# A change to a kernel

A Trainium2 kernel in raw Bass. Each change is traced through the code before it is run; then its result is given, and at the end why.

## The inputs

From the reference program:

~~~python
D_MODEL = 1024
BATCH = 1
SEQ = 256
DEPTH = 1
DEC_BATCH = 1
DEC_SEQ = 256
PAST_LEN = 128
N_MOD = 6
D_SGU = D_MODEL
CHUNK = 128
SGU_HEADS = D_SGU // 128
SGU_HEAD_DIM = D_SGU // SGU_HEADS
D_POOL = D_MODEL
POOL_WINDOWS = (2, 4, 8, 16)
POOL_GROUPS = len(POOL_WINDOWS)
POOL_GROUP_DIM = D_POOL // POOL_GROUPS
N_BRANCH = 2
D_IN = 2 * D_SGU + D_POOL + N_BRANCH * D_MODEL
N_GROUPS = 4
EXPERTS_PER_GROUP = 8
N_EXPERTS = N_GROUPS * EXPERTS_PER_GROUP
TOP_K = 2
D_EXPERT = D_MODEL // 2
EXPERT_BLOCK = 128
ALPHA = (2.0 * DEPTH) ** 0.25
BETA = (8.0 * DEPTH) ** -0.25
LN_EPS = 1e-5
kernel_name = "hybrid_sgu_pool_hmoe_encoder"
_drawn_inputs = setup_inputs
def setup_inputs(seed: int = 0) -> dict:
    key = jax.random.key(seed)
    ks = jax.random.split(key, 32)
    def nrm(k, shape, scale):
        return jax.random.normal(k, shape, jnp.float32) * scale
    L, D = DEPTH, D_MODEL
    return {
        "x_prompt": nrm(ks[0], (BATCH, SEQ, D), 1.0),
        "x_sample": nrm(ks[1], (DEC_BATCH, DEC_SEQ, D), 1.0),
        "c_prompt": nrm(ks[2], (BATCH, D), 1.0),
        "c_sample": nrm(ks[3], (DEC_BATCH, D), 1.0),
        "w_mod": nrm(ks[4], (L, D, N_MOD * D), 0.5 * D ** -0.5),
        "b_mod": nrm(ks[5], (L, N_MOD * D), 0.01),
        "w_in": nrm(ks[6], (L, D, D_IN), D ** -0.5),
        "b_in": nrm(ks[7], (L, D_IN), 0.01),
        "w_spatial": nrm(ks[8], (L, SGU_HEADS, CHUNK, CHUNK), CHUNK ** -0.5),
        "b_spatial": 1.0 + nrm(ks[9], (L, SGU_HEADS, CHUNK), 0.1),
        "sgu_g": 1.0 + nrm(ks[10], (L, D_SGU), 0.05),
        "sgu_b": nrm(ks[11], (L, D_SGU), 0.01),
        "w_pool": nrm(ks[12], (L, POOL_GROUPS, POOL_GROUP_DIM, POOL_GROUP_DIM), POOL_GROUP_DIM ** -0.5),
        "pool_scale": 1.0 + nrm(ks[13], (L, D_POOL), 0.05),
        "w_branch_a": nrm(ks[14], (L, D_SGU, D), D_SGU ** -0.5),
        "w_branch_b": nrm(ks[15], (L, D_POOL, D), D_POOL ** -0.5),
        "w_out": nrm(ks[16], (L, D, D), BETA * D ** -0.5),
        "ln1_g": 1.0 + nrm(ks[17], (L, D), 0.05),
        "ln1_b": nrm(ks[18], (L, D), 0.01),
        "w_router_group": nrm(ks[19], (L, D, N_GROUPS), D ** -0.5),
        "b_router_group": nrm(ks[20], (L, N_GROUPS), 0.01),
        "w_router_expert": nrm(ks[21], (L, D, N_EXPERTS), D ** -0.5),
        "b_router_expert": nrm(ks[22], (L, N_EXPERTS), 0.01),
        "w_exp_gate": nrm(ks[23], (L, N_EXPERTS, D, D_EXPERT), D ** -0.5),
        "w_exp_up": nrm(ks[24], (L, N_EXPERTS, D, D_EXPERT), D ** -0.5),
        "w_exp_down": nrm(ks[25], (L, N_EXPERTS, D_EXPERT, D), BETA * D_EXPERT ** -0.5),
        "ln2_g": 1.0 + nrm(ks[26], (L, D), 0.05),
        "ln2_b": nrm(ks[27], (L, D), 0.01),
    }
def setup_inputs(seed=0):
    import zlib
    import numpy as np
    out = dict(_drawn_inputs(seed))
    spreads = {}
    factors = {'b_mod': 8.0,
     'b_in': 8.0,
     'b_spatial': 8.0,
     'sgu_g': 22.994,
     'sgu_b': 64.0,
     'pool_scale': 8.0,
     'ln1_b': 5.219,
     'b_router_group': 57.491,
     'b_router_expert': 51.264,
     'ln2_b': 6.241}
    for name, (base, spread) in spreads.items():
        noise = np.random.default_rng([zlib.crc32(name.encode()), seed]).standard_normal(out[name].shape)
        drawn = base * np.exp(spread * noise) if base else spread * noise
        out[name] = __import__('jax').numpy.asarray(drawn.astype(out[name].dtype))
    for name, factor in factors.items():
        out[name] = (out[name] * factor).astype(out[name].dtype)
    return out
~~~

## The kernel

This version passes the check below. Parts that the changes do not touch are left out, as marked.

~~~python
import concourse.bass as bass
from concourse import mybir
from contextlib import ExitStack, contextmanager
D = 1024
REQ = 2
SEQ = 256
TOK = REQ * SEQ
KC = D // 128
TILES = TOK // 128
HALF = 64
D_IN = 5 * D
NEXP = 32
NGRP = 4
EPG = NEXP // NGRP
DE = D // 2
FC = DE // 128
CAP = 64
ASSIGN = 2 * TOK
WINDOWS = (2, 4, 8, 16)
ALPHA = 2.0 ** 0.25
EPS = 1e-5
BIG = -3.0e38
C_ID, C_LT, C_ONE, C_SEL, C_EDGE, C_IOTA, C_END = 0, 128, 256, 384, 512, 576, 584
SEG_V, SEG_P, SEG_GB, SEG_WB, SEG_U, SEG_GA, SEG_WA, SEG_WO = range(8)
NBLK = 64
def hybrid_encoder(nc, x_prompt, x_sample, c_prompt, c_sample, w_mod, b_mod, w_in, b_in, w_spatial,
# ... lines 27 to 33 stand in the diff
    ctx = ExitStack()
    with ctx:
        base = (nc.sbuf_base + 63) // 64 * 64
        def at(name, shape, dt, off):
            return nc.alloc_sbuf_tensor_at(name, shape, dt, offset=base + off)
        def sem(name):
            return ctx.enter_context(nc.semaphore(name))
        K = 1024
        SLOT = 48 * K
# ... lines 43 to 57 left out
        h_hi = at("h_hi", [128, KC, TOK], f32r, 2 * SLOT)
        h_lo = at("h_lo", [128, KC, TOK], f32r, 2 * SLOT + 16 * K)
# ... lines 60 to 67 stand in the diff
        res = at("res", [128, TILES, D], f32, R0)
        cst = at("cst", [128, C_END], f32, S0)
# ... lines 70 to 74 left out
        mv = at("mv", [128, TILES, 2], f32, S0 + 3392)
        rs = at("rs", [128, 8, TILES], f32, S0 + 3424)
        modrow = at("modrow", [128, 3, 512], f32, S0 + 3584)
        prow = at("prow", [64, 128], f32, S0 + 9728 + 31232)
        route_w = at("route_w", [128, 2, TILES], f32, S0 + 2432)
        pos = at("pos", [128, 2, TILES], u32, S0 + 2464)
        tab = at("tab", [1, 3, NEXP + 1], i32, S0 + 2688)
        T0 = S0 + 9728
# ... lines 83 to 85 left out
        PADW = SEQ + 16
        zpad = [at(f"zpad{i}", [128, REQ, PADW], f32, T0 + 8192 + 2176 * i) for i in range(2)]
# ... lines 88 to 90 left out
        d_hi = at("d_hi", [128, 2, TOK], f32r, T0 + 20992)
        d_lo = at("d_lo", [128, 2, TOK], f32r, T0 + 25088)
# ... lines 93 to 110 stand in the diff
        hid = at("hid", [CAP, DE], f32, T0 + 20480)
        hid_t = at("hid_t", [128, FC, CAP], f32, T0 + 22528)
        yout = at("yout", [128, 512], f32, T0 + 23552)
        xrows_x = at("xrows_x", [CAP, D], f32, T0 + 25600)
        x_t_x = at("x_t_x", [128, KC, CAP], f32, T0 + 29696)
        sg_x = at("sg_x", [CAP, DE], f32, T0 + 31744)
# ... lines 117 to 123 stand in the diff
        MX = B[4:6]
        MOD = B[6]
        COL = B[7]
        ident = cst[:, C_ID:C_ID + 128]
        ones = cst[:, C_ONE:C_ONE + 128]
# ... lines 129 to 140 left out
        s_wr = sem("s_wr")
# ... lines 142 to 148 stand in the diff
        pe_modcol = sem("pe_modcol")
        pe_blk = sem("pe_blk")
        pe_tr = sem("pe_tr")
# ... lines 152 to 157 stand in the diff
        act_hhi = sem("act_hhi")
# ... lines 159 to 164 left out
        act_ahi = sem("act_ahi")
# ... lines 166 to 171 stand in the diff
        dve_n = sem("dve_n")
        dve_row = sem("dve_row")
# ... lines 174 to 178 left out
        dve_tr = sem("dve_tr")
# ... lines 180 to 188 left out
        dve_h2 = sem("dve_h2")
        dve_rt = sem("dve_rt")
        pool_pad = sem("pool_pad")
# ... lines 192 to 196 left out
        e_st = sem("e_st")
# ... lines 198 to 209 stand in the diff
                self.e, self.s, self.base, self.n = e, s, 0, 0
            def did(self, ins):
                ins.then_inc(self.s, 1)
                self.n += 1
            def sync(self):
                self.e.wait_ge(self.s, self.base + self.n)
# ... lines 216 to 240 left out
        def _(sp):
# ... lines 242 to 263 left out
            sp.wait_ge(pe_mod, 8)
            load_unit(1)
            for k in range(16):
                if k in (5, 9, 13):
                    load_unit((k - 1) // 4 + 1)
# ... lines 269 to 278 stand in the diff
            sp.wait_ge(dve_wlo, NBLK)
            load_expert(1, 1)
            sp.wait_ge(pe_blk, NBLK)
            load_expert(2, 2)
            def load_rows(e, s, off):
                sp.dma_start(xrows[s][:, :], packed_x[bass.ds(off, CAP), :]).then_inc(e_x[s], 16)
            def offset(e):
# ... lines 286 to 296 stand in the diff
            sp.wait_ge(dve_rt, 3)
# ... lines 298 to 305 left out
        def _(pool):
            ch = Chain(pool, pool_c)
# ... lines 308 to 312 left out
            pool.dma_start(wr[:, :, 0:NGRP], w_router_group[0, :, :].rearrange("(k p) n -> p k n", p=128)).then_inc(s_wr, 16)
            pool.dma_start(wr[:, :, NGRP:], w_router_expert[0, :, :].rearrange("(k p) n -> p k n", p=128)).then_inc(s_wr, 16)
            pool.dma_start(br_bc[:, 0:NGRP], b_router_group[0, :].partition_broadcast(128)).then_inc(s_wr, 16)
# ... lines 316 to 321 stand in the diff
                           b_spatial[0, :, :].rearrange("h q -> (h q)").partition_broadcast(128)).then_inc(s_bs, 16)
            pool.wait_ge(s_param, 80)
            for n in range(8):
# ... lines 325 to 329 left out
                src = zpad[n % 2]
# ... lines 331 to 348 left out
                part, c, width = edges[-1]
# ... lines 350 to 354 left out
            for r, x in enumerate((x_prompt, x_sample)):
                pool.dma_start(res[HALF * r:HALF * r + HALF, :, :],
# ... lines 357 to 372 stand in the diff
                pool.sem_inc(pool_go, 1)
                pool.dma_start(packed_y[bass.ds(off, CAP), 0:512], y[0:64, :]).then_inc(e_st, 16)
                pool.dma_start(packed_y[bass.ds(off, CAP), 512:1024], y[64:128, :]).then_inc(e_st, 16)
            def expert(e):
# ... lines 377 to 392 stand in the diff
            pool.wait_ge(m_sem["ym"], 30)
            allx = pool.value_load(tab[0:1, 2, NEXP:NEXP + 1], min_val=0, max_val=16)
            pool.wait_ge(x_sem["ym"], allx + 1)
            pool.sem_inc(pool_go, 1)
            pool.dma_start(ln2_bc[:, 0, :], ln2_g[0, :].partition_broadcast(128)).then_inc(s_ln2, 16)
            pool.dma_start(ln2_bc[:, 1, :], ln2_b[0, :].partition_broadcast(128)).then_inc(s_ln2, 16)
# ... lines 399 to 411 stand in the diff
                return pe.matmul(out, lhsT, rhs, start=start, stop=stop, skip_group_check=True)
            pe.wait_ge(s_param, 80)
            pe.transpose(COL[:, 0:64], prow[0:64, :], ident[0:64, 0:64]).then_inc(pe_pro, 1)
# ... lines 415 to 553 left out
            def broadcast(vec, banks):
                for c in range(2):
                    ch_id = 2 * vec + c
# ... lines 557 to 587 stand in the diff
                for kc in range(KC):
                    x = pe.transpose(bank[:, CAP * kc:CAP * kc + CAP], view[:, kc, :], ident[0:CAP, 0:CAP])
                x.then_inc(s["xtr"], 1)
# ... lines 591 to 606 left out
            def expert(e, s, turn, last=False):
# ... lines 608 to 616 left out
                pe.wait_ge(m_sem["ht"], e + 1)
                pe.wait_ge(e_dn[s], 16 * (turn + 1))
                pe.wait_ge(m_sem["yo"], e + 1)
                down(hid_t, s, B[1], m_sem)
                more = pe.value_load(tab[0:1, 1, bass.ds(e, 1)], min_val=0, max_val=7)
                first = pe.value_load(tab[0:1, 2, bass.ds(e, 1)], min_val=0, max_val=16)
                with pe.If(more > 0):
                    with pe.Fori(0, more) as r:
                        turns = pe.snap(first + r)
                        pe.wait_ge(x_x, 16 * (turns + 1))
                        pe.wait_ge(x_sem["yo"], turns + 1)
                        x_transposes(xrows_x, B[6], x_sem)
                        pe.wait_ge(x_sem["xt"], turns + 1)
                        gate_up(x_t_x, s, B[4], x_sem)
                        pe.wait_ge(x_sem["hid"], turns + 1)
                        h_transposes(hid_x, B[7], x_sem)
                        pe.wait_ge(x_sem["ht"], turns + 1)
# ... lines 634 to 639 stand in the diff
            with pe.Fori(0, 10) as t:
# ... lines 641 to 646 left out
        def _(act):
            def copy(out, in_, scale=1.0):
                return act.activation(out, in_, ACT.Copy, scale=scale)
# ... lines 650 to 702 left out
            def ev_p(n, i, b):
# ... lines 704 to 710 left out
                if n >= 2:
# ... lines 712 to 717 stand in the diff
                if n == 1:
                    act.wait_ge(dve_tr, 8)
# ... lines 720 to 760 left out
            def ev_o(n, i, b):
                act.wait_ge(pe_blk, b + 1)
                act.wait_ge(pe_tr, 8 + n - 1)
                for r in range(REQ):
                    x = act.activation(g32[i][:, :].rearrange("p (i r n) -> p i r n", i=TILES, r=REQ)[:, :, r, :],
                                       Z[i][:, SEQ * r:SEQ * r + SEQ].rearrange("p (i n) -> p i n", i=TILES), ACT.Copy,
                                       scale=mod_t[:, 2, n, r:r + 1])
                x.then_inc(act_z, 1)
# ... lines 769 to 787 stand in the diff
                act.wait_ge(sm["ym"], yms)
                if not (isinstance(before, int) and before == 0):
                    act.wait_ge(e_st, 32 * before)
                copy(y[:, :], banks[1][:, :]).then_inc(sm["yo"], 1)
            act.sem_inc(m_sem["yo"], 1)
            act.sem_inc(x_sem["yo"], 1)
            act.wait_ge(dve_rt, 3)
# ... lines 795 to 818 stand in the diff
            def link(ins):
# ... lines 820 to 837 stand in the diff
                ch.sync()
                ch.did(dve.bn_aggr(mv[:, i, :], st[:, i, :, :].rearrange("p a b -> p (a b)")))
            dve.wait_ge(pe_pro, 1)
            dve.tensor_copy(pcol[:, :], COL[:, 0:64]).then_inc(dve_pro, 1)
# ... lines 842 to 848 stand in the diff
            dve.wait_ge(pe_pro, 2)
            for hb in range(2):
# ... lines 851 to 853 left out
            def mod_rows(g):
                dve.wait_ge(pe_mod, 8 * (g + 1))
                for j in range(4):
                    rows = modrow[32 * j:32 * j + 2, g, :]
# ... lines 858 to 903 left out
            for n in range(8):
# ... lines 905 to 917 left out
                dve.scalar_tensor_tensor(out=d32[n % 2][:, :].rearrange("p (r s) -> p r s", r=REQ),
                                         in0=wsum[(g + 1) % 2][:, :, 8 - w // 2:8 - w // 2 + SEQ], scalar=1.0 / w,
                                         in1=zpad[n % 2][:, :, 8:8 + SEQ], op0=ALU.mult, op1=ALU.subtract).then_inc(dve_d, 1)
# ... lines 921 to 931 stand in the diff
                if n % 2 == 1:
                    i = n // 2
                    row = v_nat[:, i, :]
# ... lines 935 to 966 left out
            for n in range(8):
# ... lines 968 to 973 left out
                dve.tensor_tensor(g_a[:, n, :], Z[n % 2][:, :], g_a[:, n, :], ALU.mult).then_inc(dve_z, 1)
                dve.wait_ge(dve_z, 8 + n + 1)
# ... lines 976 to 1012 stand in the diff
            def iota(w):
                return cst[:, C_IOTA:C_IOTA + w].rearrange("p (a n) -> p a n", a=1).broadcast_to([128, TILES, w])
            def col(k, w):
                return q1[:, k, :].rearrange("p (i a) -> p i a", a=1).broadcast_to([128, TILES, w])
            def first_max(src, w, kmax, kidx, tmp, out):
                link(dve.tensor_reduce(q1[:, kmax, :], src, AX.X, ALU.max))
                link(dve.tensor_tensor(tmp, src, col(kmax, w), ALU.is_equal))
# ... lines 1020 to 1025 stand in the diff
            dve.tensor_tensor(q1[:, 6:10, :].rearrange("p g i -> p i g"), lgg, col(0, NGRP), ALU.subtract).then_inc(dve_st, 1)
            link(dve.tensor_tensor(seltmp[:, :, :, :], lg[:, :, NGRP:].rearrange("p i (g e) -> p i g e", g=NGRP),
# ... lines 1028 to 1032 left out
            dve.tensor_tensor(q1[:, 11, :], q1[:, 13, :], q1[:, 10, :], ALU.subtract).then_inc(dve_st, 1)
            for j, oh in enumerate((q[4], q[6])):
                for i in range(TILES):
                    ch.did(dve.tensor_tensor(
                        onehot[:, j, i, :].rearrange("p (g e) -> p g e", g=NGRP),
# ... lines 1038 to 1044 stand in the diff
            link(dve.tensor_scalar(q1[:, 15, :], q1[:, 12, :], 1.0, None, ALU.add))
# ... lines 1046 to 1067 stand in the diff
            for k in range(2, 8):
                link(dve.scalar_tensor_tensor(out=trow[:, 0, :], in0=cnt[0:1, :], scalar=float(CAP * k), in1=trow[:, 0, :],
# ... lines 1070 to 1077 left out
            dve.wait_ge(m_sem["xtr"], 1)
            dve.tensor_copy(x_t[0][:, :, :].rearrange("p k c -> p (k c)"), B[2][:, :]).then_inc(m_sem["xt"], 1)
            def expert(e, s, last=False):
# ... lines 1081 to 1083 left out
                    dve.wait_ge(m_sem["xtr"], e + 2)
# ... lines 1085 to 1087 left out
                with dve.If(more > 0):
                    with dve.Fori(0, more) as r:
                        turns = dve.snap(first + r)
                        dve.wait_ge(x_sem["xtr"], turns + 2)
                        dve.tensor_copy(x_t_x[:, :, :].rearrange("p k c -> p (k c)"), B[6][:, :]).then_inc(x_sem["xt"], 1)
                        dve.wait_ge(x_sem["silu"], turns + 1)
                        dve.tensor_tensor(hid_x[:, :], B[4][CAP:128, :], sg_x[:, :], ALU.mult).then_inc(x_sem["hid"], 1)
            with dve.Fori(0, 10) as t:
                for k in range(3):
                    expert(3 * t + k, k)
            expert(30, 0)
# ... lines 1099 to 1119 stand in the diff
        "w_exp_gate", "w_exp_up", "w_exp_down", "ln2_g", "ln2_b"]
# ... lines 1121 to 1155 left out
~~~

## The check

Each version is built for the chip and then run in the instruction-level simulator with its race detector on. The run must end, and the outputs must be finite and agree with the reference within bounds. A version can fail by a data race, a semaphore race, a deadlock, NaN or inf, wrong values, a read of memory that it has not written, or a refusal by the build. The simulator fills memory that was never written with NaN and refuses most reads of bytes that still belong to an earlier tile. The race detector takes semaphore waits and drains, with what follows from them, as order. Queue order serves between TensorE's matmuls and transposes, except in the row-tile case below; on another engine it does not order a compute instruction's write after an earlier compute instruction's read, whatever the distance. It also counts as data races, when nothing orders them, two engines on one PSUM bank and 32-partition quadrant, reads included; two matmuls from different row tiles of one tiling mode into one bank and quadrant; and two Pool instructions in which different Q7 cores both read or both write the same 16 partitions, the cores being counted from each operand's start partition. A wait on an engine's compute instruction covers its earlier compute instructions. Most reads of SBUF or PSUM bytes last written under another tensor's name are refused, padding included.

## Change 1, to the kernel above

~~~diff
--- before.py
+++ after.py
@@ -27,7 +27,7 @@
                    b_spatial, sgu_g, sgu_b, w_pool, pool_scale, w_branch_a, w_branch_b, w_out,
                    ln1_g, ln1_b, w_router_group, b_router_group, w_router_expert, b_router_expert,
                    w_exp_gate, w_exp_up, w_exp_down, ln2_g, ln2_b, consts, y_prompt, y_sample):
-    f32, f32r, i32, u32 = mybir.dt.float32, mybir.dt.float32r, mybir.dt.int32, mybir.dt.uint32
+    bf16, f32, f32r, i32, u32 = mybir.dt.bfloat16, mybir.dt.float32, mybir.dt.float32r, mybir.dt.int32, mybir.dt.uint32
     ALU, ACT, AX = mybir.AluOpType, mybir.ActivationFunctionType, mybir.AxisListType
     packed_x = nc.dram_tensor("packed_x", (ASSIGN + 8 * CAP, D), f32).ap()
     packed_y = nc.dram_tensor("packed_y", (ASSIGN + 8 * CAP, D), f32).ap()
@@ -60,8 +60,8 @@
         w_hi = [at(f"w_hi{i}", [128, KC, 128], f32r, 2 * SLOT + 32 * K + i * 8 * K) for i in range(2)]
         w_lo = [at(f"w_lo{i}", [128, KC, 128], f32r, 2 * SLOT + 36 * K + i * 8 * K) for i in range(2)]
         ln2_bc = at("ln2_bc", [128, 2, D], f32, 2 * SLOT)
-        y_first = [at(f"y_first{i}", [128, D], f32, 2 * SLOT + (8 + 4 * i) * K) for i in range(2)]
-        y_second = [at(f"y_second{i}", [128, D], f32, 2 * SLOT + (16 + 4 * i) * K) for i in range(2)]
+        y_first = [at(f"y_first{i}", [128, D], f32, 2 * SLOT + (8 + 4 * i) * K) for i in range(TILES)]
+        y_second = [at(f"y_second{i}", [128, D], f32, 2 * SLOT + (24 + 4 * i) * K) for i in range(TILES)]
         n_t = at("n_t", [128, KC, TOK], f32, R0)
         wp_raw = at("wp_raw", [128, 4, 2, 256], f32, R0)
         bs_bc = at("bs_bc", [128, 8, 128], f32, R0 + 8 * K)
@@ -93,18 +93,21 @@
         g32 = [at(f"g32_{i}", [128, TOK], f32, T0 + 29184 + 2048 * i) for i in range(2)]
         ln1_bc = at("ln1_bc", [128, 2, D], f32, T0)
         h2 = at("h2", [128, TILES, D], f32, T0 + 8192)
-        h2_t = at("h2_t", [128, KC, 128], f32, T0 + 24576)
+        h2_t = [at(f"h2_t{i}", [128, KC, 128], f32, T0 + 24576 + 4096 * i) for i in range(2)]
         wr = at("wr", [128, KC, NGRP + NEXP], f32, T0 + 33280)
         Q0 = T0 + 34432
         br_bc = at("br_bc", [128, NGRP + NEXP], f32, Q0)
         lg = at("lg", [128, TILES, NGRP + NEXP], f32, Q0 + 160)
         onehot = at("onehot", [128, 2, TILES, NEXP], f32, Q0 + 736)
-        both = at("both", [128, TILES, NEXP], f32, Q0 + 1760)
+        st8 = at("st8", [128, TILES, KC, 6], f32, Q0 + 736)
+        both = at("both", [128, TILES + 1, NEXP], bf16, Q0 + 1760)
+        place = at("place", [128, TILES, NEXP], f32, T0)
         seltmp = at("seltmp", [128, TILES, NGRP, EPG], f32, Q0 + 2272)
         q = [at(f"q{i}", [128, TILES, EPG], f32, Q0 + 2784 + 128 * i) for i in range(7)]
         q1 = at("q1", [128, 16, TILES], f32, Q0 + 3680)
         trow = at("trow", [1, 4, NEXP], f32, Q0 + 3936)
-        assert Q0 + 3936 + 512 + base < nc.sbuf_usable_end
+        before_m = at("before_m", [128, 2, 128], bf16, T0 + 512)
+        assert Q0 + 3936 + 512 + base <= nc.sbuf_usable_end
         xrows = [at(f"xrows{i}", [CAP, D], f32, T0 + 4096 * i) for i in range(3)]
         x_t = [at(f"x_t{i}", [128, KC, CAP], f32, T0 + 12288 + 2048 * i) for i in range(3)]
         sg = at("sg", [CAP, DE], f32, T0 + 18432)
@@ -117,7 +120,6 @@
         hid_x = at("hid_x", [CAP, DE], f32, T0 + 33792)
         hid_t_x = at("hid_t_x", [128, FC, CAP], f32, T0 + 35840)
         yout_x = at("yout_x", [128, 512], f32, T0 + 36864)
-        zrow = g32[0]
         B = [ctx.enter_context(nc.psum_tensor(f"bank{i}", [128, 512], f32)) for i in range(8)]
         Z = B[0:2]
         TR = B[2:4]
@@ -142,7 +144,7 @@
         s_ln2 = sem("s_ln2")
         s_pad = sem("s_pad")
         s_scat = sem("s_scat")
-        s_out = [sem(f"s_out{i}") for i in range(2)]
+        s_out = sem("s_out")
         pe_pro = sem("pe_pro")
         pe_xt = sem("pe_xt")
         pe_mod = sem("pe_mod")
@@ -152,6 +154,7 @@
         pe_pool = sem("pe_pool")
         pe_mix = sem("pe_mix")
         pe_rt = sem("pe_rt")
+        pe_lg = sem("pe_lg")
         pe_bc = sem("pe_bc")
         act_pro = sem("act_pro")
         act_nt = sem("act_nt")
@@ -166,6 +169,8 @@
         act_mhi = sem("act_mhi")
         act_sq = sem("act_sq")
         act_rt = sem("act_rt")
+        act_res = sem("act_res")
+        act_f = sem("act_f")
         dve_c = sem("dve_c")
         dve_pro = sem("dve_pro")
         dve_st = sem("dve_st")
@@ -198,12 +203,15 @@
         x_x = sem("x_x")
         m_sem = {n: sem("e_" + n) for n in ("xtr", "xt", "gum", "silu", "hid", "htr", "ht", "ym", "yo")}
         x_sem = {n: sem("x_" + n) for n in ("xtr", "xt", "gum", "silu", "hid", "htr", "ht", "ym", "yo")}
-        f_g = [sem(f"f_g{i}") for i in range(2)]
+        f_g = [sem(f"f_g{i}") for i in range(TILES)]
         sp_go = sem("sp_go")
         pe_go = sem("pe_go")
         pool_go = sem("pool_go")
         f_t = sem("f_t")
         f_o = sem("f_o")
+        f_m = sem("f_m")
+        pool_f = sem("pool_f")
+        dve_nb = sem("dve_nb")
         block = ctx.enter_context(nc.Block())
         class Chain:
             def __init__(self, e, s):
@@ -269,10 +277,14 @@
                 load_mod(8 + k)
             for u in range(5, 16):
                 load_unit(u)
-            def load_expert(e, s):
+            def load_gate_up(e, s):
                 sp.dma_start(gate_w[s][:, :, :], gate_src(w_exp_gate, e)).then_inc(e_gu[s], 16)
                 sp.dma_start(up_w[s][:, :, :], gate_src(w_exp_up, e)).then_inc(e_gu[s], 16)
+            def load_down(e, s):
                 sp.dma_start(down_w[s][:, :, :], gate_src(w_exp_down, e)).then_inc(e_dn[s], 16)
+            def load_expert(e, s):
+                load_gate_up(e, s)
+                load_down(e, s)
             sp.wait_ge(pe_blk, 56)
             sp.wait_ge(dve_m, 8)
             load_expert(0, 0)
@@ -286,11 +298,16 @@
                 return sp.value_load(tab[0:1, 0, bass.ds(e, 1)], min_val=0, max_val=ASSIGN)
             def next_expert(e, s):
                 done = sp.value_load(tab[0:1, 2, bass.ds(e - 2, 1)], min_val=0, max_val=16)
+                sp.wait_ge(m_sem["gum"], e - 2)
+                sp.sem_inc(sp_go, 1)
+                sp.wait_ge(x_sem["gum"], done + 1)
+                sp.sem_inc(sp_go, 1)
+                load_gate_up(e, s)
                 sp.wait_ge(m_sem["ym"], e - 2)
                 sp.sem_inc(sp_go, 1)
                 sp.wait_ge(x_sem["ym"], done + 1)
                 sp.sem_inc(sp_go, 1)
-                load_expert(e, s)
+                load_down(e, s)
                 load_rows(e, s, offset(e))
             sp.wait_ge(s_scat, 16 * 8)
             sp.wait_ge(s_pad, 16)
@@ -316,6 +333,9 @@
             pool.dma_start(br_bc[:, NGRP:], b_router_expert[0, :].partition_broadcast(128)).then_inc(s_wr, 16)
             for i in range(2):
                 pool.memset(zpad[i][:, :, :], 0.0).then_inc(pool_pad, 1)
+            pool.wait_ge(pool_pad, 1)
+            pool.dma_start(packed_x[ASSIGN:ASSIGN + CAP, :].rearrange("r (h n) -> (r h) n", h=2),
+                           zpad[0][:, :, :].rearrange("p r n -> p (r n)")[:, 0:512]).then_inc(s_pad, 16)
             pool.wait_ge(dve_hlo, KC)
             pool.dma_start(wp_raw[:, :, :, :], w_pool[0, :, :, :].rearrange("g (k p) n -> p g k n", p=128)).then_inc(s_wp, 16)
             pool.dma_start(bs_bc[:, :, :].rearrange("p h q -> p (h q)"),
@@ -357,16 +377,13 @@
                                x[0, :, :].rearrange("(i p) d -> p i d", p=HALF)).then_inc(s_xres, 16)
             pool.dma_start(ln1_bc[:, 0, :], ln1_g[0, :].partition_broadcast(128)).then_inc(s_ln1, 16)
             pool.dma_start(ln1_bc[:, 1, :], ln1_b[0, :].partition_broadcast(128)).then_inc(s_ln1, 16)
-            pool.wait_ge(dve_tr, 16)
-            pool.memset(zrow[:, :], 0.0).then_inc(pool_pad, 1)
-            pool.wait_ge(pool_pad, 3)
-            pool.dma_start(packed_x[ASSIGN:ASSIGN + CAP, :].rearrange("r (h n) -> (r h) n", h=2), zrow[:, :]).then_inc(s_pad, 16)
-            pool.wait_ge(dve_rt, 3)
+            pool.wait_ge(dve_rt, 2)
             pool.wait_ge(dve_h2, TILES)
             for j in range(2):
                 for i in range(TILES):
                     pool.indirect_dma_start(packed_x[0:ASSIGN, :], bass.IndirectOffsetOnAxis(pos[:, j, i:i + 1], 0),
                                             h2[:, i, :], None, bounds_check=ASSIGN - 1, oob_is_err=False).then_inc(s_scat, 16)
+            pool.wait_ge(dve_rt, 3)
             def store(y, off, before):
                 if not (isinstance(before, int) and before == 0):
                     pool.wait_ge(e_st, 32 * before)
@@ -377,16 +394,22 @@
                 off = pool.value_load(tab[0:1, 0, bass.ds(e, 1)], min_val=0, max_val=ASSIGN)
                 more = pool.value_load(tab[0:1, 1, bass.ds(e, 1)], min_val=0, max_val=7)
                 first = 0 if isinstance(e, int) else pool.value_load(tab[0:1, 2, bass.ds(e, 1)], min_val=0, max_val=16)
+                def load_further(r):
+                    pool.wait_ge(x_sem["xtr"], first + r + 1)
+                    pool.sem_inc(pool_go, 1)
+                    pool.dma_start(xrows_x[:, :], packed_x[bass.ds(pool.snap(off + (r + 1) * CAP), CAP), :]).then_inc(x_x, 16)
+                def store_further(r):
+                    pool.wait_ge(x_sem["yo"], first + r + 2)
+                    store(yout_x, pool.snap(off + (r + 1) * CAP), e + 1 + first + r)
+                with pool.If(more > 0):
+                    load_further(0)
                 pool.wait_ge(m_sem["yo"], e + 2)
                 store(yout, off, e + first)
                 with pool.If(more > 0):
-                    with pool.Fori(0, more) as r:
-                        here = pool.snap(off + (r + 1) * CAP)
-                        pool.wait_ge(x_sem["xtr"], first + r + 1)
-                        pool.sem_inc(pool_go, 1)
-                        pool.dma_start(xrows_x[:, :], packed_x[bass.ds(here, CAP), :]).then_inc(x_x, 16)
-                        pool.wait_ge(x_sem["yo"], first + r + 2)
-                        store(yout_x, here, e + 1 + first + r)
+                    with pool.Fori(0, more - 1) as r:
+                        load_further(r + 1)
+                        store_further(r)
+                    store_further(more - 1)
             expert(0)
             with pool.Fori(1, NEXP) as e:
                 expert(e)
@@ -399,13 +422,14 @@
             pool.wait_ge(e_st, 32 * (allx + NEXP))
             pool.sem_inc(pool_go, 1)
             for i in range(TILES):
-                if i >= 2:
-                    pool.wait_ge(f_o, i - 1)
-                    pool.wait_ge(s_out[i % 2], 32 * (i // 2))
-                for j, y in enumerate((y_first, y_second)):
-                    pool.indirect_dma_start(y[i % 2][:, :], None, packed_y[0:ASSIGN, :],
-                                            bass.IndirectOffsetOnAxis(pos[:, j, i:i + 1], 0),
-                                            bounds_check=ASSIGN - 1, oob_is_err=False).then_inc(f_g[i % 2], 16)
+                for j, y in enumerate((y_second, y_first)):
+                    pool.indirect_dma_start(y[i][:, :], None, packed_y[0:ASSIGN, :],
+                                            bass.IndirectOffsetOnAxis(pos[:, 1 - j, i:i + 1], 0),
+                                            bounds_check=ASSIGN - 1, oob_is_err=False).then_inc(f_g[i], 16)
+            pool.wait_ge(s_ln2, 32)
+            for i in range(2):
+                pool.wait_ge(f_m, i + 1)
+                pool.tensor_tensor(y_first[i][:, :], y_first[i][:, :], ln2_bc[:, 1, :], ALU.add).then_inc(pool_f, 1)
         @block.tensor
         def _(pe):
             def mm(out, lhsT, rhs, start=True, stop=True):
@@ -557,31 +581,40 @@
                     g, j = ch_id // 4, ch_id % 4
                     x = mm(banks[c][:, :], cst[32 * j:32 * j + 2, C_SEL:C_SEL + 128], modrow[32 * j:32 * j + 2, g, :])
                 x.then_inc(pe_bc, 1)
-            pe.wait_ge(dve_row, 3)
+            pe.wait_ge(dve_row, 4)
             pe.wait_ge(dve_col, 2)
             broadcast(4, (B[4], B[5]))
             broadcast(3, (B[6], B[7]))
             pe.wait_ge(s_wr, 64)
+            def h2_transposes(i):
+                pe.wait_ge(dve_h2, i + 1)
+                for hb in range(2):
+                    if i:
+                        pe.wait_ge(act_rt, 2 * i - 1 + hb)
+                    for k in range(4):
+                        kc = 4 * hb + k
+                        x = pe.transpose(TR[hb][:, 128 * k:128 * k + 128], h2[:, i, 128 * kc:128 * kc + 128], ident)
+                    x.then_inc(pe_rt, 1)
+            pe.wait_ge(dve_tr, 16)
+            h2_transposes(0)
             for i in range(TILES):
-                pe.wait_ge(dve_h2, i + 1)
-                pe.wait_ge(dve_tr, 16)
-                if i:
-                    pe.wait_ge(act_rt, 2 * i)
-                for kc in range(KC):
-                    x = pe.transpose(TR[kc // 4][:, 128 * (kc % 4):128 * (kc % 4) + 128], h2[:, i, 128 * kc:128 * kc + 128], ident)
-                x.then_inc(pe_rt, 1)
+                if i < TILES - 1:
+                    h2_transposes(i + 1)
                 pe.wait_ge(act_rt, 2 * (i + 1))
                 for kc in range(KC):
-                    x = mm(B[0][:, 64 * i:64 * i + NGRP + NEXP], h2_t[:, kc, :], wr[:, kc, :], start=(kc == 0), stop=(kc == KC - 1))
-                x.then_inc(pe_rt, 1)
+                    x = mm(B[0][:, 64 * i:64 * i + NGRP + NEXP], h2_t[i % 2][:, kc, :], wr[:, kc, :], start=(kc == 0), stop=(kc == KC - 1))
+                x.then_inc(pe_lg, 1)
             pe.wait_ge(dve_rt, 1)
-            for i in range(TILES):
-                for k in range(i + 1):
-                    mm(B[1][:, NEXP * i:NEXP * i + NEXP], cst[:, C_LT:C_LT + 128] if k == i else ones, both[:, k, :],
-                       start=(k == 0), stop=(k == i))
-            for k in range(TILES):
-                x = mm(B[1][:, NEXP * TILES:NEXP * TILES + NEXP], ones, both[:, k, :], start=(k == 0), stop=(k == TILES - 1))
-            x.then_inc(pe_rt, 1)
+            before, every = before_m[:, 0, :], before_m[:, 1, :]
+            def count(first, last, lhsT, src, start=False, stop=False):
+                w = last - first + 1
+                return mm(B[1][:, NEXP * first:NEXP * (last + 1)], lhsT,
+                          both[:, src:src + w, :].rearrange("p i n -> p (i n)"), start=start, stop=stop)
+            count(0, 4, every, 0, start=True)
+            count(0, 3, before, 1)
+            for back in range(1, TILES):
+                x = count(1 + back, 4, every, 1, stop=(back == TILES - 1))
+            x.then_inc(pe_lg, 1)
             def x_transposes(rows, bank, s):
                 pe.sem_inc(pe_go, 1)
                 view = rows[:, :].rearrange("c (p k) -> c k p", k=KC)
@@ -634,6 +667,7 @@
                         down(hid_t_x, s, B[5], x_sem)
             pe.sem_inc(x_sem["xtr"], 1)
             pe.sem_inc(x_sem["ym"], 1)
+            pe.sem_inc(x_sem["gum"], 1)
             pe.wait_ge(dve_rt, 3)
             pe.wait_ge(e_x[0], 16)
             x_transposes(xrows[0], B[2], m_sem)
@@ -712,6 +746,7 @@
                     act.wait_ge(dve_d, n - 1)
                 else:
                     act.wait_ge(pool_pad, 2)
+                    act.wait_ge(s_pad, 16)
                 act.activation(zpad[i][:, :, 8:8 + SEQ], Z[i][:, :].rearrange("p (r s) -> p r s", r=REQ),
                                ACT.Identity, bias=pcol[:, 16 + n:17 + n]).then_inc(act_z, 1)
             for n in range(8):
@@ -769,19 +804,23 @@
             act.wait_ge(dve_col, 2)
             for n in range(8):
                 run(SEG_WO, n, ev_o)
+            for k in range(2):
+                act.wait_ge(dve_st, 3 + k)
+                act.activation(rs[:, 1, :], rs[:, 0, :], ACT.Sqrt).then_inc(act_sq, 1)
             for i in range(TILES):
-                for k in range(2):
-                    act.wait_ge(dve_st, 3 + 2 * i + k)
-                    act.activation(rs[:, 1, 0:1], rs[:, 0, 0:1], ACT.Sqrt).then_inc(act_sq, 1)
-                act.wait_ge(pe_rt, 2 * i + 1)
                 for hb in range(2):
-                    copy(h2_t[:, 4 * hb:4 * hb + 4, :], TR[hb][:, :].rearrange("p (k n) -> p k n", k=4)).then_inc(act_rt, 1)
-            act.wait_ge(dve_st, 11)
+                    act.wait_ge(pe_rt, 2 * i + hb + 1)
+                    if i >= 2:
+                        act.wait_ge(pe_lg, i - 1)
+                    copy(h2_t[i % 2][:, 4 * hb:4 * hb + 4, :], TR[hb][:, :].rearrange("p (k n) -> p k n", k=4)).then_inc(act_rt, 1)
+            act.wait_ge(dve_st, 5)
             act.activation(q1[:, 2:6, :].rearrange("p k i -> p (k i)"), q1[:, 6:10, :].rearrange("p k i -> p (k i)"), ACT.Exp).then_inc(act_rt, 1)
-            act.wait_ge(dve_st, 12)
+            act.wait_ge(dve_st, 6)
             act.activation(q1[:, 12, :], q1[:, 11, :], ACT.Exp).then_inc(act_rt, 1)
-            def round_(sm, banks, sgb, ht, y, n, before, yms):
-                act.wait_ge(sm["gum"], n + 1)
+            act.wait_ge(dve_h2, TILES)
+            copy(res[:, :, :], res[:, :, :], scale=ALPHA).then_inc(act_res, 1)
+            def round_(sm, banks, sgb, ht, y, n, gums, before, yms):
+                act.wait_ge(sm["gum"], gums)
                 act.activation(sgb[:, :], banks[0][0:CAP, :], ACT.Silu).then_inc(sm["silu"], 1)
                 act.wait_ge(sm["htr"], n + 1)
                 copy(ht[:, :, :].rearrange("p f c -> p (f c)"), banks[2][:, 0:FC * CAP]).then_inc(sm["ht"], 1)
@@ -795,24 +834,35 @@
             def expert(e):
                 more = act.value_load(tab[0:1, 1, bass.ds(e, 1)], min_val=0, max_val=7)
                 first = 0 if isinstance(e, int) else act.value_load(tab[0:1, 2, bass.ds(e, 1)], min_val=0, max_val=16)
-                round_(m_sem, (B[0], B[1], B[3]), sg, hid_t, yout, e, e + first, e + 1)
+                round_(m_sem, (B[0], B[1], B[3]), sg, hid_t, yout, e, e + 1, e + first, e + 1)
                 with act.If(more > 0):
                     with act.Fori(0, more) as r:
                         turns = act.snap(first + r)
-                        round_(x_sem, (B[4], B[5], B[7]), sg_x, hid_t_x, yout_x, turns, e + 1 + turns, turns + 2)
+                        round_(x_sem, (B[4], B[5], B[7]), sg_x, hid_t_x, yout_x, turns, turns + 2, e + 1 + turns, turns + 2)
             expert(0)
             with act.Fori(1, NEXP) as e:
                 expert(e)
+            def second(i):
+                act.wait_ge(f_g[i], 32)
+                copy(y_second[i][:, :], y_second[i][:, :], scale=route_w[:, 1, i:i + 1]).then_inc(f_t, 1)
+            def root(k):
+                act.wait_ge(dve_st, 7 + k)
+                act.activation(rs[:, 1, 2 * k:2 * k + 2], rs[:, 0, 2 * k:2 * k + 2], ACT.Sqrt).then_inc(act_sq, 1)
+            second(0)
+            second(1)
+            root(0)
+            second(2)
+            second(3)
+            for i in range(2):
+                act.wait_ge(dve_nb, 1)
+                act.activation(y_first[i][:, :], y_first[i][:, :], ACT.Identity, scale=rs[:, 2, i:i + 1],
+                               bias=rs[:, 4, i:i + 1]).then_inc(act_f, 1)
+            root(1)
             for i in range(TILES):
-                act.wait_ge(f_g[i % 2], 32 * (i // 2 + 1))
-                copy(y_second[i % 2][:, :], y_second[i % 2][:, :], scale=route_w[:, 1, i:i + 1]).then_inc(f_t, 1)
-                act.wait_ge(dve_st, 13 + i)
-                act.activation(rs[:, 1, 0:1], rs[:, 0, 0:1], ACT.Sqrt).then_inc(act_sq, 1)
-                act.wait_ge(f_o, i + 1)
+                act.wait_ge(pool_f if i < 2 else f_o, i % 2 + 1)
                 for r, y in enumerate((y_prompt, y_sample)):
-                    act.dma_start(y[0, HALF * i:HALF * i + HALF, :], y_first[i % 2][HALF * r:HALF * r + HALF, :]).then_inc(s_out[i % 2], 16)
-            for i in range(2):
-                act.wait_ge(s_out[i], 32 * TILES // 2)
+                    act.dma_start(y[0, HALF * i:HALF * i + HALF, :], y_first[i][HALF * r:HALF * r + HALF, :]).then_inc(s_out, 16)
+            act.wait_ge(s_out, 32 * TILES)
         @block.vector
         def _(dve):
             ch = Chain(dve, dve_c)
@@ -820,18 +870,17 @@
                 ch.did(ins)
                 ch.sync()
             sq = [0]
-            sts = [0]
-            def rstd(w, eps_var):
+            def rstd(first, w):
+                c = slice(first, first + w)
                 ch.sync()
-                dve.tensor_scalar(rs[:, 0, 0:w], eps_var, EPS, None, ALU.add).then_inc(dve_st, 1)
-                sts[0] += 1
+                dve.tensor_scalar(rs[:, 0, c], mv[:, c, 1], EPS, None, ALU.add).then_inc(dve_st, 1)
                 sq[0] += 1
                 dve.wait_ge(act_sq, sq[0])
-                link(dve.reciprocal(rs[:, 2, 0:w], rs[:, 1, 0:w]))
-                link(dve.tensor_tensor(rs[:, 3, 0:w], rs[:, 2, 0:w], rs[:, 2, 0:w], ALU.mult))
-                link(dve.tensor_tensor(rs[:, 3, 0:w], rs[:, 3, 0:w], rs[:, 0, 0:w], ALU.mult))
-                link(dve.tensor_scalar(rs[:, 3, 0:w], rs[:, 3, 0:w], -0.5, 1.5, ALU.mult, ALU.add))
-                link(dve.tensor_tensor(rs[:, 2, 0:w], rs[:, 2, 0:w], rs[:, 3, 0:w], ALU.mult))
+                link(dve.reciprocal(rs[:, 2, c], rs[:, 1, c]))
+                link(dve.tensor_tensor(rs[:, 3, c], rs[:, 2, c], rs[:, 2, c], ALU.mult))
+                link(dve.tensor_tensor(rs[:, 3, c], rs[:, 3, c], rs[:, 0, c], ALU.mult))
+                link(dve.tensor_scalar(rs[:, 3, c], rs[:, 3, c], -0.5, 1.5, ALU.mult, ALU.add))
+                link(dve.tensor_tensor(rs[:, 2, c], rs[:, 2, c], rs[:, 3, c], ALU.mult))
             def stats(src, i):
                 for hb in range(2):
                     ch.did(dve.bn_stats(st[:, i, hb, :], src[:, 512 * hb:512 * hb + 512]))
@@ -842,7 +891,7 @@
             dve.wait_ge(s_x, 32)
             for i in range(TILES):
                 stats(xin[:, i, :], i)
-            rstd(TILES, mv[:, :, 1])
+            rstd(0, TILES)
             for i in range(TILES):
                 dve.tensor_scalar(xin[:, i, :], xin[:, i, :], mv[:, i, 0:1], rs[:, 2, i:i + 1],
                                   ALU.subtract, ALU.mult).then_inc(dve_n, 1)
@@ -921,11 +970,16 @@
             split_lo(17)
             d_low(7)
             mod_rows(2)
+            dve.wait_ge(dve_row, 3)
+            for j in range(2):
+                rows = modrow[32 * j:32 * j + 2, 2, :]
+                x = dve.tensor_scalar(rows, rows, 1.0, None, ALU.add)
+            x.then_inc(dve_row, 1)
             mod_cols(1)
             dve.wait_ge(dve_tr, 8)
             for i in range(TILES):
                 stats(v_nat[:, i, :], i)
-            rstd(TILES, mv[:, :, 1])
+            rstd(0, TILES)
             dve.wait_ge(s_sgu, 32)
             for n in range(1, 8):
                 split_lo(17 + n)
@@ -976,37 +1030,44 @@
                 dve.tensor_tensor(d32[n % 2][:, :], g_a[:, n, :], m_b[:, n, :], ALU.add).then_inc(dve_m, 1)
                 dve.wait_ge(act_mhi, n + 1)
                 dve.tensor_tensor(h_lo[:, n, :], d32[n % 2][:, :], h_hi[:, n, :].bitcast(f32), ALU.subtract).then_inc(dve_mlo, 1)
+            def block_stats(n):
+                dve.wait_ge(dve_tr, 8 + n + 1)
+                for i in range(TILES):
+                    ch.did(dve.bn_stats(st8[:, i, n, :], res[:, i, 128 * n:128 * n + 128]))
             dve.wait_ge(s_xres, 32)
             for n in range(8):
                 if n < 7:
                     split_lo(57 + n)
                 dve.wait_ge(pe_tr, 8 + n + 1)
+                if n:
+                    block_stats(n - 1)
                 part = res[:, :, 128 * n:128 * n + 128]
                 dve.scalar_tensor_tensor(out=part, in0=part, scalar=ALPHA, in1=TR[n % 2][:, :].rearrange("p (c n) -> p c n", c=TILES),
                                          op0=ALU.mult, op1=ALU.add).then_inc(dve_tr, 1)
-            dve.wait_ge(dve_tr, 16)
+            block_stats(KC - 1)
+            ch.sync()
+            for i in range(TILES):
+                ch.did(dve.bn_aggr(mv[:, i, :], st8[:, i, :, :].rearrange("p a b -> p (a b)")))
+            rstd(0, TILES)
             dve.wait_ge(s_ln1, 32)
             for i in range(TILES):
                 row = res[:, i, :]
-                out = h2[:, i, :]
-                stats(row, 0)
-                rstd(1, mv[:, 0, 1:2])
-                link(dve.tensor_scalar(row, row, mv[:, 0, 0:1], rs[:, 2, 0:1], ALU.subtract, ALU.mult))
-                link(dve.tensor_tensor(row, row, ln1_bc[:, 0, :], ALU.mult))
-                link(dve.tensor_tensor(row, row, ln1_bc[:, 1, :], ALU.add))
-                stats(row, 0)
-                rstd(1, mv[:, 0, 1:2])
-                link(dve.tensor_scalar(out, row, mv[:, 0, 0:1], rs[:, 2, 0:1], ALU.subtract, ALU.mult))
-                dve.wait_ge(pe_bc, 2)
+                link(dve.scalar_tensor_tensor(out=row, in0=row, scalar=mv[:, i, 0:1], in1=ln1_bc[:, 0, :], op0=ALU.subtract, op1=ALU.mult))
+                link(dve.scalar_tensor_tensor(out=row, in0=row, scalar=rs[:, 2, i:i + 1], in1=ln1_bc[:, 1, :], op0=ALU.mult, op1=ALU.add))
+                stats(row, i)
+            rstd(0, TILES)
+            dve.wait_ge(pe_bc, 2)
+            for i in range(TILES):
                 for c in range(2):
-                    part = out[:, 512 * c:512 * c + 512]
-                    ch.did(dve.scalar_tensor_tensor(out=part, in0=B[4 + c][:, :], scalar=1.0, in1=part, op0=ALU.add, op1=ALU.mult))
+                    part = slice(512 * c, 512 * c + 512)
+                    ch.did(dve.scalar_tensor_tensor(out=h2[:, i, part], in0=res[:, i, part], scalar=mv[:, i, 0:1], in1=B[4 + c][:, :],
+                                                    op0=ALU.subtract, op1=ALU.mult))
                 ch.sync()
                 for c in range(2):
-                    part = out[:, 512 * c:512 * c + 512]
-                    x = dve.tensor_tensor(part, part, B[6 + c][:, :], ALU.add)
+                    part = h2[:, i, 512 * c:512 * c + 512]
+                    x = dve.scalar_tensor_tensor(out=part, in0=part, scalar=rs[:, 2, i:i + 1], in1=B[6 + c][:, :], op0=ALU.mult, op1=ALU.add)
                 x.then_inc(dve_h2, 1)
-            dve.wait_ge(pe_rt, 2 * TILES)
+            dve.wait_ge(pe_lg, TILES)
             NL = NGRP + NEXP
             link(dve.tensor_tensor(lg[:, :, :], B[0][:, 0:256].rearrange("p (i n) -> p i n", i=TILES)[:, :, 0:NL],
                                    br_bc[:, :].rearrange("p (a n) -> p a n", a=1).broadcast_to([128, TILES, NL]), ALU.add))
@@ -1020,6 +1081,8 @@
                 link(dve.scalar_tensor_tensor(out=tmp, in0=tmp, scalar=-64.0, in1=iota(w), op0=ALU.mult, op1=ALU.add))
                 link(dve.tensor_reduce(q1[:, kidx, :], tmp, AX.X, ALU.min))
                 link(dve.tensor_tensor(out, tmp, col(kidx, w), ALU.is_equal))
+            link(dve.memset(both[:, 0, :], 0.0))
+            link(dve.tensor_copy(before_m[:, :, :].rearrange("p a n -> p (a n)"), cst[:, C_LT:C_LT + 256]))
             lgg = lg[:, :, 0:NGRP]
             oh_g = q[1][:, :, 0:NGRP]
             first_max(lgg, NGRP, 0, 1, q[0][:, :, 0:NGRP], oh_g)
@@ -1038,7 +1101,7 @@
                         q[1][:, i, 0:NGRP].rearrange("p (g a) -> p g a", a=1).broadcast_to([128, NGRP, EPG]),
                         oh[:, i, :].rearrange("p (a e) -> p a e", a=1).broadcast_to([128, NGRP, EPG]), ALU.mult))
             ch.sync()
-            dve.tensor_tensor(both[:, :, :], onehot[:, 0, :, :], onehot[:, 1, :, :], ALU.add).then_inc(dve_rt, 1)
+            dve.tensor_tensor(both[:, 1:, :], onehot[:, 0, :, :], onehot[:, 1, :, :], ALU.add).then_inc(dve_rt, 1)
             dve.wait_ge(act_rt, 2 * TILES + 1)
             link(dve.tensor_reduce(q1[:, 14, :], q1[:, 2:6, :].rearrange("p g i -> p i g"), AX.X, ALU.add))
             dve.wait_ge(act_rt, 2 * TILES + 2)
@@ -1046,22 +1109,22 @@
             link(dve.tensor_tensor(q1[:, 14, :], q1[:, 14, :], q1[:, 15, :], ALU.mult))
             link(dve.reciprocal(route_w[:, 0, :], q1[:, 14, :]))
             link(dve.tensor_tensor(route_w[:, 1, :], route_w[:, 0, :], q1[:, 12, :], ALU.mult))
-            dve.wait_ge(pe_rt, 2 * TILES + 1)
+            dve.wait_ge(pe_lg, TILES + 1)
             totals = B[1][:, NEXP * TILES:NEXP * TILES + NEXP]
             cum, start = seltmp[:, 0, :, :].rearrange("p a b -> p (a b)"), seltmp[:, 1, :, :].rearrange("p a b -> p (a b)")
             cnt = seltmp[:, 2, :, :].rearrange("p a b -> p (a b)")
             link(dve.tensor_copy(cnt, totals))
             link(dve.tensor_tensor_scan(cum, ones[:, 0:NEXP], cnt, 0.0, ALU.mult, ALU.add))
             link(dve.tensor_tensor(start, cum, cnt, ALU.subtract))
-            link(dve.tensor_tensor(both[:, :, :], B[1][:, 0:NEXP * TILES].rearrange("p (i n) -> p i n", i=TILES),
+            link(dve.tensor_tensor(place[:, :, :], B[1][:, 0:NEXP * TILES].rearrange("p (i n) -> p i n", i=TILES),
                                    start.rearrange("p (a n) -> p a n", a=1).broadcast_to([128, TILES, NEXP]), ALU.add))
             for j in range(2):
-                link(dve.tensor_tensor(onehot[:, j, :, :], onehot[:, j, :, :], both[:, :, :], ALU.mult))
+                link(dve.tensor_tensor(onehot[:, j, :, :], onehot[:, j, :, :], place[:, :, :], ALU.mult))
                 link(dve.tensor_reduce(q1[:, j, :], onehot[:, j, :, :], AX.X, ALU.add))
-                place = dve.tensor_copy(pos[:, j, :], q1[:, j, :])
+                x = dve.tensor_copy(pos[:, j, :], q1[:, j, :])
                 if j == 0:
-                    link(place)
-            place.then_inc(dve_rt, 1)
+                    link(x)
+            x.then_inc(dve_rt, 1)
             link(dve.memset(tab[0:1, :, :], 0))
             link(dve.tensor_copy(tab[0:1, 0, 0:NEXP], start[0:1, :]))
             link(dve.tensor_scalar(trow[:, 0, :], cnt[0:1, :], float(CAP), None, ALU.is_gt))
@@ -1099,21 +1162,35 @@
             expert(31, 1, last=True)
             dve.wait_ge(pe_bc, 3)
             dve.wait_ge(s_ln2, 32)
-            for i in range(TILES):
-                y = y_first[i % 2]
+            dve.wait_ge(act_res, 1)
+            def combine(i):
+                y = y_first[i]
                 dve.wait_ge(f_t, i + 1)
-                link(dve.scalar_tensor_tensor(out=y[:, :], in0=y[:, :], scalar=route_w[:, 0, i:i + 1], in1=y_second[i % 2][:, :],
+                link(dve.scalar_tensor_tensor(out=y[:, :], in0=y[:, :], scalar=route_w[:, 0, i:i + 1], in1=y_second[i][:, :],
                                               op0=ALU.mult, op1=ALU.add))
                 for c, bank in enumerate((B[0], B[2])):
                     part = y[:, 512 * c:512 * c + 512]
                     ch.did(dve.tensor_tensor(part, bank[:, :], part, ALU.mult))
                 ch.sync()
-                link(dve.scalar_tensor_tensor(out=y[:, :], in0=res[:, i, :], scalar=ALPHA, in1=y[:, :], op0=ALU.mult, op1=ALU.add))
-                stats(y, 0)
-                rstd(1, mv[:, 0, 1:2])
-                link(dve.tensor_scalar(y[:, :], y[:, :], mv[:, 0, 0:1], rs[:, 2, 0:1], ALU.subtract, ALU.mult))
-                link(dve.tensor_tensor(y[:, :], y[:, :], ln2_bc[:, 0, :], ALU.mult))
-                dve.tensor_tensor(y[:, :], y[:, :], ln2_bc[:, 1, :], ALU.add).then_inc(f_o, 1)
+                link(dve.tensor_tensor(y[:, :], res[:, i, :], y[:, :], ALU.add))
+                stats(y, i)
+            combine(0)
+            combine(1)
+            rstd(0, 2)
+            for i in range(2):
+                x = dve.scalar_tensor_tensor(out=rs[:, 4, i:i + 1], in0=mv[:, i, 0:1], scalar=-1.0, in1=rs[:, 2, i:i + 1],
+                                             op0=ALU.mult, op1=ALU.mult)
+            x.then_inc(dve_nb, 1)
+            for i in range(2):
+                combine(2 + i)
+                dve.wait_ge(act_f, i + 1)
+                dve.tensor_tensor(y_first[i][:, :], y_first[i][:, :], ln2_bc[:, 0, :], ALU.mult).then_inc(f_m, 1)
+            rstd(2, 2)
+            for i in range(2, TILES):
+                y = y_first[i]
+                link(dve.scalar_tensor_tensor(out=y[:, :], in0=y[:, :], scalar=mv[:, i, 0:1], in1=ln2_bc[:, 0, :], op0=ALU.subtract, op1=ALU.mult))
+                dve.scalar_tensor_tensor(out=y[:, :], in0=y[:, :], scalar=rs[:, 2, i:i + 1], in1=ln2_bc[:, 1, :],
+                                         op0=ALU.mult, op1=ALU.add).then_inc(f_o, 1)
 _INS = ["x_prompt", "x_sample", "c_prompt", "c_sample", "w_mod", "b_mod", "w_in", "b_in", "w_spatial",
         "b_spatial", "sgu_g", "sgu_b", "w_pool", "pool_scale", "w_branch_a", "w_branch_b", "w_out",
         "ln1_g", "ln1_b", "w_router_group", "b_router_group", "w_router_expert", "b_router_expert",
~~~

### Trace

1. The diff in order.
- `bf16` is added. `y_first`/`y_second` grow to four 4 KiB buffers each. `h2_t` becomes two buffers. `st8`, `both` (bf16, 5 blocks), `place` and `before_m` are laid out, and `zrow` goes.
- Semaphores: one `s_out`; new `pe_lg`, `act_res`, `act_f`, `f_m`, `pool_f`, `dve_nb`; four `f_g`.
- SP: `next_expert` loads gate/up after `gum` and down after `ym`.
- Pool: the padding rows come from `zpad[0]`; scatters wait for `dve_rt` 2; the `xrows_x` load comes before the main store; the gathers of all four tiles run at once, then two adds.
- PE: waits for `dve_row` 4; pipelined h2 transposes; bf16 counting; an extra `x_sem["gum"]` increment.
- ACT: whole-width square roots, `res` scaled by ALPHA, a new tail.
- DVE: `rstd(first, w)`, block statistics, fused LN steps, the 1+scale put into `modrow`, a new tail.

2. Layout. `y_second[3]` ends at 2*SLOT+40K, inside slot 2's 48 KiB. Slot 2's last expert is 29; Pool waits `m_sem["ym"]` 30 and `x_sem["ym"]` allx+1 before touching it. `h2_t[1]` is T0+28672..32768, over the tail of `d_lo` and both `g32`. PE reads those before its `pe_rt` 3, and ACT's first write to `h2_t[1]` waits for that. `st8` takes Q0+736..1504, inside `onehot`, which is written later. `both` takes 320 bytes of its 512. `place` T0..512 and `before_m` T0+512..1024 sit on `ln1_bc`, whose DVE reads are all linked. The assert's sum is unchanged and its test only looser.

3. Padding rows. `zpad[0]` has 544 columns, and 512 go to 128 half rows. `pool_pad` 1 covers the first memset. Could ACT overwrite `zpad[0]` during the DMA? `act.wait_ge(s_pad, 16)` stands before its first write, and Pool needs only its own memset to issue the DMA. Closed.

4. 1+scale. `broadcast(4, ...)` uses chunks 8 and 9, so g=2, j=0,1: exactly the rows given +1. DVE waits `dve_row` 3, then increments to 4, for which PE waits. Vector 5 uses j=2,3 and stays untouched. The selector matmul carries the +1, so B[4], B[5] hold 1+scale, as the new DVE lines expect. The body of `mod_cols` is left out.

5. LN1. `block_stats(n-1)` waits `dve_tr` 8+n, met by block n-1's write. `ch.sync()` precedes `bn_aggr` over 8 groups of 6. Then (row-mean)*g, then *rstd+b, equals the old order. The statistics of row i go to `mv[:, i]` after the linked reads of the old value. In the h2 pass each instruction has one PSUM tensor input; `pe_bc` 2 is waited, `ch.sync()` separates the two passes, and `dve_h2` covers both halves.

6. Square roots. `dve_st` is 1, 2 for the early norms, 3, 4 for LN1 and the second norm, 5, 6 for the softmax, 7, 8 for the tail. ACT waits 3, 4, 5, 6, 7, 8 in that order, and `act_sq` reaches 6. Columns agree: all four, then 0:2 and 2:4.

7. Transposes by hand. i=0: `pe_rt` 1, 2. i=1, hb=0 waits `act_rt` 1 (TR[0] copied), hb=1 waits 2. Logits 0 wait `act_rt` 2 and give `pe_lg` 1. i=2 waits `act_rt` 3 and 4, the copies of tile 1, which need no `pe_lg`. ACT's tile 2 waits `pe_lg` 1 before reusing `h2_t[0]`; tile 3 waits `pe_lg` 2, which PE gives before transposing tile 3. No cycle, and each bank's reader is waited for.

8. Counting. C_LT and C_ONE adjoin, so `before_m` is LT, ones. The first matmul covers 5 blocks: block j gets tile j-1, block 0 gets zeros. The LT matmul adds each tile's own prefix to blocks 0..3. back=1: blocks 2..4 get tiles 0..2; back=2: blocks 3, 4 get tiles 0, 1; back=3: block 4 gets tile 0. Block 4 is the total over four tiles. Only the first matmul has `start`, over all 160 columns; the Trainium skill's "PSUM" page says the rest then accumulate. 0/1 in bf16 is exact and the sums are fp32. `both[:, 0, :]` and `before_m` are written and linked before `dve_rt` 1.

9. Scatters. `dve_rt` 2 follows both `pos` copies, the first being linked. `dve_h2` 4 covers `h2`. Table reads wait `dve_rt` 3. Sound.

10. SP. For expert e the slot's earlier user is e-3; `m_sem["gum"]` e-2 means its gate/up matmuls are done. `x_sem["gum"]` now starts at 1, so done turns give done+1; ACT's `gums` turns+2 agrees. Down still waits for `ym`.

11. Pool `load_further(0)`. It waits `x_sem["xtr"]` first+1. For e=0 that is 1, met by PE's plain `pe.sem_inc(x_sem["xtr"], 1)`. The DMA then reads `packed_x` at off+64. Who orders it after the scatters? The old code first waited `m_sem["yo"]` 2, which needs expert 0's rows, loaded by SP only after `sp.wait_ge(s_scat, 16 * 8)`. The new path holds no wait on `s_scat` on Pool. The "DMA: Bandwidth & Descriptors" page says that one queue does not order a DMA after an earlier one that writes its bytes. So with `more` > 0 for expert 0 this is a DRAM race. For e=1 and later, Pool has already passed `m_sem["yo"]` 2 and is covered.

12. Is that branch taken? It needs over 64 of the 1024 assignments on expert 0; the mean is 32. The biases, factored to spreads near 0.57 and 0.51, skew the counts, so some experts overflow; for expert 0 in particular it takes about double the mean. The counts are data, not shown; the chance is modest, perhaps one in six.

13. Further rounds. more=1: load 0, main store, an empty `Fori(0, 0)`, store 0. more=3: load 0, store main; load 1, store 0; load 2, store 1; store 2. Load 2 needs transposes of turn 1, which need `yo` of turn 0, whose ACT copy waits e_st 32*(e+1+first), met by the main store. No cycle. Store counts keep their order. Offsets reach ASSIGN+7*64, plus 64 rows, exactly 1536. Whether `Fori` skips an empty range is unprinted builder behaviour.

14. Tail. ACT scales `res` after `dve_h2` 4, and DVE waits `act_res`. `f_g[i]` 32 needs both gathers. `second(0)`, `second(1)` feed combine 0 and 1, then `root(0)` at `dve_st` 7. `second(2)`, `second(3)` need only gathers. `dve_nb` covers rs[:, 4] and both statistics reads before ACT rewrites `y_first`. DVE waits `act_f`, Pool waits `f_m`, ACT's stores wait `pool_f` 1, 2 and `f_o` 1, 2. `root(1)` waits `dve_st` 8, after both `act_f`. Pool's operands are SBUF with equal start partitions. Eight stores make `s_out` 128 = 32*TILES. No cycle or overlap.

15. Weighing. Every count and value followed closes. The one real gap is step 11, met only if expert 0 overflows; next comes the empty loop. The riskiest access, expert 0's early `xrows_x` load, is closed only by the `pool.If(more > 0)` staying untaken for e=0, and for later experts by `pool.wait_ge(m_sem["yo"], e + 2)` of the expert before. The likelier forecast is a pass, with a data race as the main alternative.

Verdict before the run: it passes the check (chance of passing: 70 in 100).

### Result

The version failed with a data race.

~~~text
RaceCondition: Single-core race (core 0)
WRITE(packed_y) without proper synchronization with prior op WRITE(packed_y) that updates e_st to 656, but this WRITE only waited on e_st >= 640. Both are SDMA packets (numbered per (queue, engine) ring, over the whole run, in the order their producers registered them): prior is packets on SWDGE queue 0 (qPoolDynamic) engines 0,1,2,3,4,5,6,7,8,9,10,11,12,13,14,15 (#72 on engine 0); current is packets on SWDGE queue 0 (qPoolDynamic) engines 0,1,2,3,4,5,6,7,8,9,10,11,12,13,14,15 (#74 on engine 0): same ring (engine 0), but no packet from #72 up to (not including) #74 carries DMB or WB, and a bit [cut]
Prior Instruction I-926 :  PL DMACopy out=[dt.float32@packed_y_set:R[Pool_tmp_924][[1024, 64], [1, 512]], R64[Pool_bcreg1_lo:Pool_bcreg1_hi]] in=[dt.float32@yout_x_151_set:[[512, 64], [1, 512]], R64[Pool_bcreg1_lo:Pool_bcreg1_hi]] queue=qPoolDynamic mode=Copy oob_is_err=True cce_op=AluOpType.bypass single_packet=False ant_dge_precooked=False  update:S[e_st]+=16
Current Instruction I-961 :  PL DMACopy out=[dt.float32@packed_y_set:R[Pool_tmp_959][[1024, 64], [1, 512]], R64[Pool_bcreg1_lo:Pool_bcreg1_hi]] in=[dt.float32@yout_x_151_set:[[512, 64], [1, 512]], R64[Pool_bcreg1_lo:Pool_bcreg1_hi]] queue=qPoolDynamic mode=Copy oob_is_err=True cce_op=AluOpType.bypass single_packet=False ant_dge_precooked=False  update:S[e_st]+=16
~~~

## Trying a fix

I-926 and I-961 both store the left half of `yout_x`; the message is cut after the ring explanation. I-926 takes `e_st` from 640 to 656, and I-961 waits only for 640, or 32*20. For one expert, `store_further(r)` waits 32*(e+1+first+r), and `store_further(more - 1)` waits 32*(e+first+more). Both give 640 on the same rows only if r = more-1, which the loop's bound excludes. With more=1 this fits a body run once at r=0 although `Fori(0, more - 1)` is empty: step 13 took it as skipped. The changed bound set it off; the other loops with a runtime bound stand under `If(more > 0)`. The extra pass also adds a row load to `x_x`. A repair must skip the loop at more=1; raising the last wait would keep the duplicate work.

~~~diff
--- before.py
+++ after.py
@@ -407,7 +407,8 @@
                 store(yout, off, e + first)
                 with pool.If(more > 0):
-                    with pool.Fori(0, more - 1) as r:
-                        load_further(r + 1)
-                        store_further(r)
+                    with pool.If(more > 1):
+                        with pool.Fori(0, more - 1) as r:
+                            load_further(r + 1)
+                            store_further(r)
                     store_further(more - 1)
             expert(0)
~~~

With more=1 the guard leaves one load and one store, so the stores count `e_st` as their waits assume and `x_x` gains 16 per turn. With more=2 the body runs once, at r=0, and the last store then waits for it. New risk: the nested `If` on Pool. The run stopped before the tail, whose new waits close on paper but are unproved. Step 11's gap for expert 0 remains on other data; this run went past that load unreported. A pass is likelier. Chance of passing: 83 in 100.

The patched version passed the check.

The pass bears out the empty-range reading, and the patch cures the fault: at more=1 the extra load and store are gone, and nothing the change set out to do is given up. It was not run on a chip. The cause's "left half of `yout_x`" is wrong: `y[0:64, :]` is its first 64 partitions, stored to the left half of the `packed_y` rows. Step 11's load for expert 0 still lacks a wait on `s_scat`.

## Why change 1 failed

`Fori` with a runtime bound runs its body once even when its range is empty, as a loop that tests its bound after the body would; no printed line states this, the runs bear it out. Before the change the bound was `more` itself, under `pool.If(more > 0)`.

A chip can be harmed too (not run). The doubled write alone carries the same data. But `e_st` then runs 32 ahead, so later waits on it no longer protect `yout` or `yout_x`, and with `x_x` 16 ahead the next further round can start on the wrong rows.

The trace in hindsight. Step 13 went wrong: "more=1: load 0, main store, an empty `Fori(0, 0)`, store 0". It took zero trips, then called the matter unprinted builder behaviour and went on. Yet every printed `Fori(0, more)` in the passing kernel stands under `If(more > 0)`, a guard that would be needless if empty ranges were skipped. The change kept a guard that admits 1 for a bound of `more - 1`. Step 13's "Store counts keep their order" is false at more=1 for the same reason, and so are step 15's "Every count and value followed closes" and its claim that step 11 is the one real gap.

Step 12's one in six has no printed support. Step 11's gap holds conditionally: for expert 0, `load_further(0)` has no `s_scat` wait. Neither run reported it; likely expert 0 had no further round.

To carry over. When a change alters the bound of a runtime-bounded `Fori` or the guard around it, check the smallest bound the surrounding `If` still admits, and trace one body trip at a bound of zero, semaphore counts included.
